# A change to a kernel

A Trainium2 kernel in raw Bass. Each change is traced through the code before it is run; then its result is given, and at the end why.

## The inputs

From the reference program:

~~~python
D_MODEL = 1024
BATCH = 1
SEQ = 256
DEPTH = 2
N_A_LAYERS = DEPTH // 2
N_B_LAYERS = DEPTH - N_A_LAYERS
A_HEADS = 8
A_HEAD_DIM = 128
A_WIDTH = A_HEADS * A_HEAD_DIM
A_CONV = 4
A_CHUNK = 64
B_HEADS = 16
B_GROUPS = 2
B_HPG = B_HEADS // B_GROUPS
B_HEAD_DIM = 64
B_WIDTH = B_HEADS * B_HEAD_DIM
N_BRANCH = 3
L_CMP = 32
CMP_STRIDE = 16
CMP_HIDDEN = 256
L_SLC = 64
N_SEL = 16
WINDOW = 512
Q_BLOCK = 64
NUM_BUCKETS = 32
MAX_DISTANCE = 128
EPS = 1e-6
NEG_INF = -1e30
SEL_BOOST = 1e9
CHUNK = 64
N_MIXERS = 2
N_SB_LAYERS = (DEPTH + 1) // 2
N_RG_LAYERS = DEPTH // 2
SB_HEADS = 16
SB_HEAD_DIM = D_MODEL // SB_HEADS
Q_BLOCK_2 = 128
RG_WIDTH = D_MODEL
RG_BLOCKS = 16
RG_BLOCK_DIM = RG_WIDTH // RG_BLOCKS
RG_CONV = 4
RG_C = 8.0
D_FF = 4 * D_MODEL
_drawn_inputs = setup_inputs
def setup_inputs(seed=0):
    out = dict(first_inputs(seed))
    for name, value in second_inputs(seed + 1).items():
        if name != "x":
            out[name + "_2"] = value
    return out
def setup_inputs(seed=0):
    import zlib
    import numpy as np
    out = dict(_drawn_inputs(seed))
    spreads = {}
    factors = {'rel_bias': 4.528,
     'ada_b': 2.994,
     'norm_g': 6.985,
     'a_onorm_g': 8.0,
     'kv_norm_g': 8.0,
     'cmp_pos_k': 8.0,
     'cmp_pos_v': 8.0,
     'cmp_k_w1': 4.197,
     'cmp_k_w2': 4.169,
     'norm_mix_2': 5.027,
     'norm_mlp_2': 3.659,
     'rg_conv_b_2': 5.342,
     'rg_b_a_2': 64.0,
     'rg_b_x_2': 49.05,
     'norm_final_2': 7.561}
    for name, (base, spread) in spreads.items():
        noise = np.random.default_rng([zlib.crc32(name.encode()), seed]).standard_normal(out[name].shape)
        drawn = base * np.exp(spread * noise) if base else spread * noise
        out[name] = __import__('jax').numpy.asarray(drawn.astype(out[name].dtype))
    for name, factor in factors.items():
        out[name] = (out[name] * factor).astype(out[name].dtype)
    return out
~~~

## The kernel

This version passes the check below. Parts that the changes do not touch are left out, as marked.

~~~python
from contextlib import ExitStack
import numpy as np
import concourse.bass as bass
from concourse import mybir
F32 = mybir.dt.float32
F32R = mybir.dt.float32r
BF16 = mybir.dt.bfloat16
ALU = mybir.AluOpType
ACT = mybir.ActivationFunctionType
AX = mybir.AxisListType.X
P = 128
T = 256
MT = T // P
D = 1024
KC = D // P
# ... lines 16 to 22 left out
BH, BG, HD = 16, 2, 64
# ... lines 24 to 26 left out
NCMP = (T - L_CMP) // CMP_STRIDE + 1
# ... lines 28 to 87 left out
def weight_blocks(I):
    out = []
    def rows(name, w, cols, k0, nk, kind="mm"):
        src = w.rearrange("(c p) n -> p c n", p=P)[:, k0:k0 + nk, cols]
        out.append((kind, name, src, nk, src.shape[2]))
# ... lines 93 to 158 left out
class Chain:
    def __init__(self, eng, sem):
        self.eng, self.sem, self.n = eng, sem, 0
    def mark(self, ins):
        ins.then_inc(self.sem, 1)
        self.n += 1
    def settle(self):
        self.eng.wait_ge(self.sem, self.n)
    def link(self, ins):
        self.mark(ins)
        self.settle()
def build(nc, I, O):
# ... lines 171 to 179 left out
    with ExitStack() as ctx:
        def sb(name, shape, dt=F32, where=ctx):
# ... lines 182 to 189 left out
        S = Semaphores()
        G = [ctx.enter_context(nc.psum_tensor(f"G{i}", [P, 512], F32)) for i in range(4)]
        TB = [ctx.enter_context(nc.psum_tensor(f"T{i}", [P, 512], F32)) for i in range(2)]
        X = [ctx.enter_context(nc.psum_tensor(f"X{i}", [P, 512], F32)) for i in range(2)]
# ... lines 194 to 224 left out
        with ExitStack() as first:
            def fsb(name, shape, dt=F32):
                return sb(name, shape, dt, first)
# ... lines 228 to 230 left out
            bias_cmp = fsb("bias_cmp", [P, MT, BH, NCMP])
# ... lines 232 to 270 left out
            with ExitStack() as b_layer:
                def bsb(name, shape, dt=F32):
                    return sb(name, shape, dt, b_layer)
                qB = bsb("qB", [P, KC, T])
                kdup = [bsb(f"kdup{i}", [P, BG, T]) for i in range(2)]
                vtok = [bsb(f"vtok{i}", [P, MT, P]) for i in range(2)]
                kc_T = bsb("kc_T", [P, BG, NCMP])
# ... lines 278 to 300 left out
                pc = bsb("pc", [P, MT, BH, NCMP])
# ... lines 302 to 367 left out
        def branch_sum(eng, ch, j):
            cs = slice(4 * j * HD, (4 * j + 4) * HD)
            for q in range(MT):
                z2 = sz[:, q, 1:3, cs].rearrange("p b (h d) -> p b h d", d=HD)
                ch.mark(eng.tensor_tensor(z2, z2, fac[:, q, 1:3, 4 * j:4 * j + 4].unsqueeze(3).to_broadcast([P, 2, 4, HD]),
                                          ALU.mult))
            ch.settle()
            for q in range(MT):
                ch.mark(eng.tensor_tensor(xn[:, q, cs], sz[:, q, 1, cs], sz[:, q, 2, cs], ALU.add))
        def add_compressed(eng, q, cs):
            return eng.tensor_tensor(xn[:, q, cs], xn[:, q, cs], sz[:, q, 0, cs], ALU.add)
        @block.sync
        def _(sp):
            sp.dma_start(params[:, :], I["params"]).then_inc(S["params_in"], 16)
            for b, (kind, _, src, nk, n) in enumerate(blocks):
# ... lines 383 to 389 left out
                sp.dma_start(slot_view(raw[s], b), src).then_inc(S[f"raw_in{s}"], 16)
# ... lines 391 to 395 left out
        def _(pool):
# ... lines 397 to 408 left out
            def ada_add(a):
# ... lines 410 to 417 left out
                if a % 2 == 1:
                    pool.wait_ge(S["ada_used"], a)
                    ch.link(nc.gpsimd.tensor_tensor(acc, acc, w[:, 0, :], ALU.add))
                    first = 1
                else:
                    ch.link(nc.gpsimd.tensor_tensor(acc, w[:, 0, :], w[:, 1, :], ALU.add))
                    first = 2
                for c in range(first, 4):
                    ins = nc.gpsimd.tensor_tensor(acc, acc, w[:, c, :], ALU.add)
# ... lines 427 to 436 left out
            for m in range(MT):
                ch.mark(nc.gpsimd.tensor_tensor(x_first[:, m], o_first[:, m],
# ... lines 439 to 467 left out
            for i, w in enumerate(("rg_w_a_2", "rg_w_x_2")):
                src = I[w][0].rearrange("(c two) i j -> two i c j", two=2)
                for half in range(2):
                    hp = slice(half * 64, half * 64 + 64)
                    pool.dma_start(wbd[i][hp, :, hp], src[half]).then_inc(S["wbd_in"], 16)
# ... lines 473 to 477 left out
        def _(act):
# ... lines 479 to 491 left out
            def square_sum(src, dst, total):
                ch.mark(nc.scalar.activation(dst, src, ACT.Square, accum_out=total))
            def root(dst, first_half, second_half, power=-0.5):
                ch.settle()
                ch.link(nc.scalar.activation(ss_half[:, :], first_half, ACT.Identity, scale=1.0 / D, bias=eps_col))
                for m in range(MT):
                    ch.mark(nc.scalar.activation(lnss[:, m:m + 1], second_half[:, m:m + 1], ACT.Ln, scale=1.0 / D,
# ... lines 499 to 501 left out
            def norm_stats(r):
# ... lines 503 to 505 left out
                for i, (m, half) in enumerate([(0, 0), (0, 1), (1, 0), (1, 1)]):
# ... lines 507 to 510 left out
                    if half == 0:
                        ch.mark(nc.scalar.activation(ss_half[:, m:m + 1], ss[:, 0, m:m + 1], ACT.Identity, scale=1.0 / D,
# ... lines 513 to 530 left out
            def transposed_hi(call, scale=None, shifted=None, after=None):
# ... lines 532 to 535 left out
                for g in range(4):
# ... lines 537 to 541 left out
                    else:
                        for c in range(2):
                            k = 2 * g + c
                            src = bank[:, c * T:(c + 1) * T]
                            if shifted is None:
                                ins = nc.scalar.activation(hT_hi[:, k, :], src, ACT.Copy, scale=scale(k))
                            else:
                                ins = nc.scalar.activation(hT_hi[:, k, :], src, ACT.Identity,
# ... lines 550 to 577 left out
            nc.scalar.activation(bias_cmp[:, :, :, :].rearrange("p q h n -> p q n h"),
# ... lines 579 to 644 left out
            for hg in range(2):
# ... lines 646 to 656 left out
                if hg == 1:
                    act.wait_ge(S["o1_sb"], 1)
                    for m in range(MT):
                        for h in range(4):
                            ch.mark(nc.scalar.activation(tpair[0][:, 0, 0:P], osb[:, m, h * P:(h + 1) * P], ACT.Square,
# ... lines 662 to 713 left out
            for i in range(2):
                for g in range(BG):
                    src = tpair[0][g * HD:(g + 1) * HD, i, :]
                    ch.mark(nc.scalar.activation(tok2[i][0:HD, g, :], src, ACT.Copy))
                    ins = nc.scalar.activation(tok2[i][HD:P, g, 0:T - 1], src[:, 1:T], ACT.Copy)
                    if (i, g) != (1, 1):
                        ch.mark(ins)
            ins.then_inc(S["fm_out"], 1)
            for br in range(2):
                act.wait_ge(S["kv_raw"], 2 + br)
                bank = X[(f0 + 1 + br) % 2]
                for m in range(MT):
                    ins = nc.scalar.activation(vtok[br][:, m, :], bank[:, T + m * P:T + (m + 1) * P], ACT.Copy,
                                               scale=rstd[:, m:m + 1])
                    ch.mark(ins)
                split_for(m0 + 1 + br)
                for g in range(BG):
                    for half in range(2):
                        ins = nc.scalar.activation(kdup[br][half * HD:(half + 1) * HD, g, :],
                                                   tpair[1][g * HD:(g + 1) * HD, br, :], ACT.Copy)
                        if (g, half) != (1, 1):
                            ch.mark(ins)
# ... lines 736 to 749 left out
            for f in range(4):
                m = first_mm["b_q"] + f
                act.wait_ge(S["w_used"], m + 1)
                nc.scalar.activation(qB[:, 2 * f:2 * f + 2, :], X[(f0 + f) % 2][:, :].rearrange("p (c t) -> p c t", c=2),
# ... lines 754 to 761 left out
            for b in range(Z_TANH):
# ... lines 763 to 767 left out
                if b == 2:
                    act.wait_ge(S["cmp_kv"], 1)
                    for half in range(2):
                        ins = nc.scalar.activation(kc_T[half * HD:(half + 1) * HD, :, :],
                                                   TB[0][0:HD, 0:BG * NCMP].rearrange("p (g n) -> p g n", g=BG), ACT.Copy)
                        ins.then_inc(S["cmp_k"], 1)
# ... lines 774 to 779 left out
                for t in range(MT):
                    ins = nc.scalar.activation(sz_of(b, t), G[2 * (b % 2) + t][:, :], ACT.Silu)
                    if t == 0:
                        ch.mark(ins)
                ins.then_inc(S["tm_out"], 1)
                split_for(m + 1)
            act.preload_act_table_set("exp_and_others")
            def head_exp(h):
                act.wait_ge(S["nmx"], h + 1)
                for br in range(2):
                    for q in range(MT):
                        i = 2 * br + q
                        sl_ = slice(0, P) if q == 0 else slice(P, 3 * P)
                        ins = nc.scalar.activation(pr[h % 2][:, br, sl_], pr[h % 2][:, br, sl_], ACT.Exp,
                                                   bias=nmx[:, h % 2, i:i + 1], accum_out=esum[:, h, br, q:q + 1])
                        if i < 3:
                            ch.mark(ins)
                ins.then_inc(S["p_ready"], 1)
            def z_tanh(i):
                j, t = Z_TANH + i // 2, i % 2
                if t == 0:
                    act.wait_ge(S["tile0"], 4 + j + 1)
                else:
                    act.wait_ge(S["w_used"], first_mm["b_z"] + 2 * j + 2)
                nc.scalar.activation(sz_of(j, t), G[2 + t][:, :], ACT.Tanh, scale=0.5).then_inc(S["tanh"], 1)
            m = first_mm["b_z"] + 2 * Z_TANH
            split_for(m)
            head_exp(0)
            z_tanh(0)
            z_tanh(1)
            split_for(m + 1)
            head_exp(1)
            for h in range(BH):
                if h in Z_TILES:
                    z_tanh(2 + Z_TILES.index(h))
                act.wait_ge(S["p_tr"], h + 1)
                if h >= 2:
                    act.wait_ge(S["o_head"], h - 1)
                nc.scalar.activation(pT[h % 2][:, 0, :], TB[0][:, 0:384], ACT.Copy).then_inc(S["pT0"], 1)
                if h in Z_SPLITS:
# ... lines 820 to 829 stand in the diff
            y1_hi(1)
            log_exp_tables()
            m = first_mm["b_out"]
            split_for(m)
            split_for(m + 1)
            for n in range(2):
                if n == 1:
                    split_for(m + 2)
                    act.wait_ge(S["w_used"], m + 3)
                    x_hi("sb", 0)
                    split_for(m + 3)
                    act.wait_ge(S["w_used"], m + 4)
                    x_hi("sb", 1)
                for t in range(MT):
                    cs = slice(n * 512, (n + 1) * 512)
                    act.wait_ge(S["x_ready"], XR[2] - 3 + 2 * n + t)
                    ch.settle()
                    square_sum(xres[:, t, cs], tpair[0][:, :, :].rearrange("p c t -> p (c t)"), ss[:, n, t:t + 1])
                    act.wait_ge(S["x_gain"], 2 * n + t + 1)
                    square_sum(xn[:, t, cs], tpair[1][:, :, :].rearrange("p c t -> p (c t)"), ss_g[:, n, t:t + 1])
            root(rstd[:, :], ss[:, 0, :], ss[:, 1, :]).then_inc(S["rstd"], 1)
            act.wait_ge(S["r_parts"], 1)
            root(rstd_sq[:, :], ss_g[:, 0, :], ss_g[:, 1, :]).then_inc(S["rstd"], 1)
            act.wait_ge(S["r_row"], 2)
            nc.scalar.activation(r_row[:, :], TB[0][:, 0:T], ACT.Copy).then_inc(S["r_row_sb"], 1)
            f0 = 19
            for f in range(8):
                split_for(first_mm["sb_qk"] + f)
            for b in range(2):
                m = first_mm["sb_v"] + 2 * b
                split_for(m)
                act.wait_ge(S["w_used"], m + 2)
                for t in range(MT):
                    ins = nc.scalar.activation(vS[:, t, b * 512:(b + 1) * 512], G[2 * (b % 2) + t][:, :], ACT.Copy,
                                               scale=r_sb[:, t:t + 1])
                    if t == 0:
                        ch.mark(ins)
                ins.then_inc(S["tm_out"], 1)
                split_for(m + 1)
# ... lines 869 to 924 left out
            def rg_sigmoids(c):
                act.wait_ge(S["rg_gates"], c + 1)
                for k in (2 * c, 2 * c + 1):
                    for dst, bank, b in ((rr, G[c % 2], "rg_ba"), (ii, G[2 + c % 2], "rg_bx")):
                        ins = nc.scalar.activation(dst[:, k, :], bank[:, (k % 2) * T:(k % 2 + 1) * T], ACT.Sigmoid,
                                                   bias=param(b)[:, k:k + 1])
                        if (k, b) != (2 * c + 1, "rg_bx"):
                            ch.mark(ins)
# ... lines 933 to 936 left out
                for k in (2 * c, 2 * c + 1):
                    ch.mark(nc.scalar.activation(th[:, k, :], rr[:, k, :], ACT.Tanh, scale=sl8[:, k:k + 1]))
            def rg_logs(c):
# ... lines 940 to 945 left out
                for k in (2 * c, 2 * c + 1):
                    ch.mark(nc.scalar.activation(rr[:, k, :], rr[:, k, :], ACT.Exp, scale=nsl8[:, k:k + 1]))
# ... lines 948 to 980 left out
        def _(dve):
# ... lines 982 to 997 left out
            def ada_sum():
# ... lines 999 to 1007 left out
                for c in range(4):
# ... lines 1009 to 1011 left out
                    else:
                        if c == 0:
                            dve.wait_ge(S["ada_used"], a)
                        ins = nc.vector.scalar_tensor_tensor(acc, w[:, c, :], csil[:, k:k + 1], acc, ALU.mult, ALU.add)
# ... lines 1016 to 1023 left out
            def modulation(layer):
                dve.wait_ge(S["ada_cols"], layer + 1)
                ch.mark(nc.vector.tensor_tensor(mod_tmp[:, :], X[0][:, 8:16], param(f"ada_scale{layer}"), ALU.add))
                ch.mark(nc.vector.tensor_tensor(mod_shift[layer][:, :], X[0][:, 0:8], param(f"ada_shift{layer}"), ALU.add))
                ch.settle()
                nc.vector.scalar_tensor_tensor(mod_scale[layer][:, :], mod_tmp[:, :], 1.0, param(f"norm_g{layer}"),
                                               ALU.add, ALU.mult).then_inc(S["mod"], 1)
# ... lines 1031 to 1046 left out
            def shifted_lo(call, layer):
                for g in range(4):
                    dve.wait_ge(S["hT_hi"], 4 * TR[call] + g + 1)
                    for c in range(2):
                        k = 2 * g + c
                        ch.mark(nc.vector.tensor_scalar(tpair[g % 2][:, c, :], TR_BANK[g][:, c * T:(c + 1) * T],
                                                        mod_scale[layer][:, k:k + 1], mod_shift[layer][:, k:k + 1],
                                                        ALU.mult, ALU.add))
# ... lines 1055 to 1083 left out
            ch.mark(nc.vector.tensor_scalar(bay[:, :, 0:8], ba[:, :, 0:8], -1.0, None, ALU.mult))
            ch.mark(nc.vector.tensor_tensor(bay[:, :, 8:16], ba[:, :, 8:16],
                                            param("dt_bias").unsqueeze(1).to_broadcast([P, MT, AH]), ALU.add))
# ... lines 1087 to 1097 left out
            def norm_factors():
# ... lines 1099 to 1101 left out
                nc.vector.scalar_tensor_tensor(cj[:, :, :], lnk, 0.5, gcs[:, 0:2, :], ALU.mult, ALU.add).then_inc(S["ge"], 1)
                ch.link(nc.vector.scalar_tensor_tensor(ge[:, :, :], lnk, -0.5, gcs[:, 0:2, :], ALU.mult, ALU.add))
# ... lines 1104 to 1106 left out
            for f in range(12):
# ... lines 1108 to 1114 left out
                for k in range(CONV):
                    for c in range(2):
                        acc = cacc[f % 2][:, c, :]
                        src = xpad[f % 2][:, c, k:k + T]
                        wk = wconv[:, k, 2 * f + c:2 * f + c + 1]
                        if k == 0:
                            ins = nc.vector.tensor_scalar(acc, src, wk, None, ALU.mult)
                        else:
                            ins = nc.vector.scalar_tensor_tensor(acc, src, wk, acc, ALU.mult, ALU.add)
                        if (k, c) != (CONV - 1, 1):
                            ch.mark(ins)
# ... lines 1126 to 1137 left out
            def spread_arg(dst, bank, m, hg, mask):
                for h in range(4):
                    ins = nc.vector.scalar_tensor_tensor(dst[:, h, :], quad(bank)[:, h, :],
                                                         cj[:, m, 4 * hg + h:4 * hg + h + 1], const(mask),
                                                         ALU.subtract, ALU.add)
                ins.then_inc(S["dec_arg"], 1)
            def gate_row_0(i):
# ... lines 1145 to 1147 left out
                nc.vector.tensor_tensor(gate_bc[0][:, cs], X[1][:, :], gate_bc[0][:, cs], ALU.add).then_inc(S["gate_sb"], 1)
# ... lines 1149 to 1156 left out
            for hg in range(2):
# ... lines 1158 to 1232 left out
                ch.mark(nc.vector.tensor_tensor(osl[0], quad(G[1]), bc4(rq[:, 0, hs]), ALU.mult))
# ... lines 1234 to 1237 left out
                ch.mark(nc.vector.tensor_tensor(osl[1], quad(X[0]), bc4(eg[:, 1, hs]), ALU.mult))
                dve.wait_ge(S["o1"], hg + 1)
                ch.settle()
                ch.link(nc.vector.tensor_tensor(osl[1], osl[1], quad(TB[1]), ALU.add))
# ... lines 1242 to 1244 left out
            for m in range(MT):
                ch.mark(nc.vector.tensor_tensor(xn[:, m, 512:D], osb[:, m, 512:D], osb[:, m, 512:D], ALU.mult))
            ch.settle()
            for m in range(MT):
                ins = nc.vector.tensor_reduce(onn3[:, m, 4:8], xn[:, m, 512:D].rearrange("p (h d) -> p h d", h=4), AX, ALU.add)
                if m == 0:
                    ch.mark(ins)
# ... lines 1252 to 1254 left out
            for m in range(MT):
                for h in range(4, AH):
# ... lines 1257 to 1259 left out
                    if h < AH - 1:
                        ch.mark(ins)
# ... lines 1262 to 1264 left out
            def gate_row_1():
                dve.wait_ge(S["gate_rows"], 3)
                for i in range(2):
                    cs = slice(i * 512, (i + 1) * 512)
                    nc.vector.tensor_tensor(gate_bc[1][:, cs], X[i][:, :], gate_bc[1][:, cs], ALU.add).then_inc(S["gate_sb"], 1)
# ... lines 1270 to 1280 left out
            def residual(n, stage, pair, gate=None):
                cs = slice(n * 512, (n + 1) * 512)
                for m in range(MT):
# ... lines 1284 to 1291 left out
                    nc.vector.tensor_tensor(xres[:, m, cs], xres[:, m, cs], added, ALU.add).then_inc(S["x_ready"], 1)
# ... lines 1293 to 1324 left out
            for i, w in enumerate(("pos_k", "pos_v")):
                for g in range(BG):
                    base = tok2[i][:, g, :]
                    for c in range(0, 16, 8):
                        src = base[:, 2 * c:2 * c + 16 * NCMP].rearrange("p (n x) -> p x n", x=16)[:, 0:16:2, :]
                        dst = win[i][:, c:c + 8, g, :]
                        ins = nc.vector.tensor_tensor(dst, src, param(w)[:, c:c + 8].unsqueeze(2).to_broadcast([P, 8, NCMP]),
                                                      ALU.add)
                        if (g, c) != (1, 8):
                            ch.mark(ins)
                ins.then_inc(S["win"], 1)
            dve.wait_ge(S["fm_out"], 15)
            shifted_lo("h1", 1)
            m = first_mm["b_gate"]
            split_for(m)
            dve.wait_ge(S["tanh"], 1)
            ch.link(nc.vector.tensor_scalar(gsig[:, :, :, :], gsig[:, :, :, :], 0.5, 0.5, ALU.mult, ALU.add))
            late = gsig[:, :, :, BH // 2:BH]
            ch.mark(nc.vector.tensor_scalar(late, late, 0.5, None, ALU.mult))
            for i in range(2):
                dve.wait_ge(S["win_hi"], i + 1)
                nc.vector.tensor_tensor(win_lo[i][:, :, :], win[i][:, :, :, :].rearrange("p c g n -> p c (g n)"),
                                        win_hi[i][:, :, :].bitcast(F32), ALU.subtract).then_inc(S["win_lo"], 1)
            for m in range(first_mm["b_q"], first_mm["b_z"]):
                split_for(m)
            for b in range(Z_TANH):
                split_for(first_mm["b_z"] + 2 * b)
                split_for(first_mm["b_z"] + 2 * b + 1)
            dve.wait_ge(S["cmp_rep"], 1)
            for g in range(BG):
                nc.vector.tensor_tensor(vbd[g][:, :, :],
                                        TB[1][0:8 * NCMP, 128 + g * HD:128 + (g + 1) * HD].unsqueeze(1)
                                        .to_broadcast([8 * NCMP, 8, HD]),
                                        const("blockmask")[0:8 * NCMP, :].unsqueeze(2)
                                        .to_broadcast([8 * NCMP, 8, HD]), ALU.mult).then_inc(S["vbd"], 1)
            def scores(h):
                dve.wait_ge(S["s_head"], h + 1)
                if h >= 2:
                    dve.wait_ge(S["p_tr"], h - 1)
                for br in range(2):
                    for q in range(MT):
                        i = 2 * br + q
                        cs, ts = (slice(0, P), slice(P, T)) if q == 0 else (slice(P, 3 * P), slice(0, T))
                        ch.mark(nc.vector.tensor_tensor_reduce(pr[h % 2][:, br, cs], G[br][:, cs], toep[:, h, ts], 1.0, -BIG,
# ... lines 1369 to 1374 stand in the diff
                    src = X[h2 % 2][:, :].rearrange("p (h b q d) -> p q b h d", h=2, b=2, q=MT)[:, q]
                    dst = sz[:, q, 1:3, h2 * P:(h2 + 1) * P].rearrange("p b (h d) -> p b h d", h=2)
                    ins = nc.vector.tensor_tensor(dst, dst, src, ALU.mult)
                    if q == 0:
                        ch.mark(ins)
                ins.then_inc(S["o_used"], 1)
            def factors(j):
                hs = slice(4 * j, 4 * j + 4)
                dve.wait_ge(S["p_ready"], 4 * j + 4)
                for q in range(MT):
                    for br in range(2):
                        ch.mark(nc.vector.tensor_copy(sums[:, q, 1 + br, hs], esum[:, hs, br, q]))
                ch.settle()
                ch.link(nc.vector.reciprocal(fac[:, :, 1:3, hs], sums[:, :, 1:3, hs]))
                nc.vector.tensor_tensor(fac[:, :, 1:3, hs], fac[:, :, 1:3, hs], gsig[:, :, 1:3, hs], ALU.mult)\
                    .then_inc(S["fac"], 1)
            def z_silu(i):
                j, t = Z_TANH + i // 2, i % 2
# ... lines 1393 to 1411 stand in the diff
                nc.vector.tensor_tensor(flat, flat, cfac.unsqueeze(2).to_broadcast([P, MT * BH, NCMP]), ALU.subtract)\
                    .then_inc(S["c_arg"], 1)
            def c_scale():
                dve.wait_ge(S["c_exp"], 1)
                ch.link(nc.vector.tensor_reduce(cmx[:, :, :], pc[:, :, :, :], AX, ALU.add))
                ch.link(nc.vector.tensor_scalar(cmx[:, :, :], cmx[:, :, :], 1e-30, None, ALU.max))
                ch.link(nc.vector.reciprocal(fac[:, :, 0, :], cmx[:, :, :]))
                ch.link(nc.vector.tensor_tensor(cmx[:, :, :], fac[:, :, 0, :], gsig[:, :, 0, :], ALU.mult))
                nc.vector.tensor_tensor(flat, flat, cfac.unsqueeze(2).to_broadcast([P, MT * BH, NCMP]), ALU.mult)\
                    .then_inc(S["c_arg"], 1)
            def c_gated(q):
                dve.wait_ge(S["c_out"], q + 1)
                for g in range(BG):
                    dst = sz[:, q, 0, g * 512:(g + 1) * 512]
                    ins = nc.vector.tensor_tensor(dst, dst, G[2 + g][:, :], ALU.mult)
                    if g == 0:
                        ch.mark(ins)
                ins.then_inc(S["c_used"], 1)
            def y1_lo(half):
                for g in (2 * half, 2 * half + 1):
                    dve.wait_ge(S["hT_hi"], 4 * TR["y1"] + g + 1)
                    nc.vector.tensor_tensor(hT_lo[:, 2 * g:2 * g + 2, :], Y1_BANK[g][:, :].rearrange("p (c t) -> p c t", c=2),
                                            hT_hi[:, 2 * g:2 * g + 2, :].bitcast(F32), ALU.subtract).then_inc(S["hT_lo"], 1)
            scores(0)
            m = first_mm["b_z"] + 2 * Z_TANH
            split_for(m)
            z_silu(0)
            z_silu(1)
            scores(1)
            split_for(m + 1)
            gate_row_1()
            for h in range(BH):
                dve.wait_ge(S["p_tr"], h + 1)
                if h >= 2:
                    dve.wait_ge(S["o_head"], h - 1)
                nc.vector.tensor_copy(pT[h % 2][:, 1, :], TB[1][:, 0:384]).then_inc(S["pT1"], 1)
                if h in Z_TILES:
                    z_silu(2 + Z_TILES.index(h))
                if h + 2 < BH:
                    scores(h + 2)
                if h in Z_SPLITS:
                    split_for(first_mm["b_z"] + 8 + Z_SPLITS.index(h))
                if h >= 2 and h % 2 == 0:
                    if h == 2:
                        dve.wait_ge(S["tm_out"], 4)
                    if h == 10:
                        dve.wait_ge(S["z_out"], 6)
                    gated_heads(h // 2 - 1)
# ... lines 1460 to 1475 stand in the diff
            factors(3)
            dve.wait_ge(S["fac"], 4)
            branch_sum(nc.vector, ch, 3)
            ch.settle()
            dve.wait_ge(S["c_used"], 2)
            for q in range(MT):
                add_compressed(nc.vector, q, slice(768, D)).then_inc(S["xn_ready"], 1)
            y1_lo(1)
            project("b_out", 10, "sb", gate_bc[1])
            dve.wait_ge(S["rstd"], RSTD["sb"])
            both = rstd[:, :].unsqueeze(1).to_broadcast([P, 2, MT])
            ch.link(nc.vector.tensor_tensor(ss_g[:, :, :], ss_g[:, :, :], both, ALU.mult))
            nc.vector.tensor_tensor(ss_g[:, :, :], ss_g[:, :, :], both, ALU.mult).then_inc(S["r_parts"], 1)
            dve.wait_ge(S["rstd"], RSTD["sb2"])
            nc.vector.tensor_tensor(r_sb[:, :], rstd[:, :], rstd_sq[:, :], ALU.mult).then_inc(S["r_parts"], 1)
            dve.wait_ge(S["x_gain"], 4)
            for m in range(MT):
                for half in range(2):
                    cs = slice(half * 512, (half + 1) * 512)
                    nc.vector.tensor_scalar(xres[:, m, cs], xn[:, m, cs], rstd[:, m:m + 1], None, ALU.mult)\
                        .then_inc(S["x_ready"], 1)
            dve.wait_ge(S["r_row_sb"], 2)
            for f in range(8):
                dve.wait_ge(S["w_used"], first_mm["sb_qk"] + f + 1)
                dst = (qS if f < 4 else kS)[:, 2 * (f % 4):2 * (f % 4) + 2, :]
                nc.vector.scalar_tensor_tensor(dst, X[(19 + f) % 2][:, :].rearrange("p (c t) -> p c t", c=2),
                                               HD ** -0.5 if f < 4 else 1.0,
                                               r_row[:, :].unsqueeze(1).to_broadcast([P, 2, T]),
                                               ALU.mult, ALU.mult).then_inc(S["fm_out"], 1)
                split_for(first_mm["sb_qk"] + f)
            for b in range(4):
                split_for(first_mm["sb_v"] + b)
            def z_first(h):
                dve.wait_ge(S["z_head"], h + 1)
                if h >= 2:
                    dve.wait_ge(S["z_sum"], h - 1)
                nc.vector.tensor_scalar(es[h % 2][:, :, :], G[h % 4][:, 0:384].rearrange("p (c n) -> p c n", c=3), 30.0,
                                        None, ALU.min).then_inc(S["z_min"], 1)
            def z_second(h):
# ... lines 1515 to 1517 left out
            def sb_out(g):
                dve.wait_ge(S["sb_pv"], 4 * g + 4)
                for q in range(MT):
                    src = X[g % 2][:, :].rearrange("p (h q d) -> p q h d", h=4, q=MT)[:, q]
                    dst = xn[:, q, g * T:(g + 1) * T].rearrange("p (h d) -> p h d", h=4)
                    ins = nc.vector.tensor_copy(dst, src)
# ... lines 1524 to 1534 left out
            def mlp_dve(layer):
# ... lines 1536 to 1557 left out
                for i in range(4):
# ... lines 1559 to 1564 left out
                    nc.vector.scalar_tensor_tensor(xres[:, m, cs], G[2 * m + n_][:, :], rstd_sq[:, m:m + 1], xres[:, m, cs],
                                                   ALU.mult, ALU.add).then_inc(S["x_ready"], 1)
# ... lines 1567 to 1573 left out
            ch.mark(nc.vector.tensor_scalar(nsl8[:, :], param("lam"), -1.0, None, ALU.mult))
# ... lines 1575 to 1589 left out
            def conv(f):
                dve.wait_ge(S["fm_out"], f0 + f + 1)
                for k in range(CONV):
                    for c in range(2):
                        kc = 2 * f + c
                        acc = xc[:, kc, :]
                        src = xp2[f % 2][:, c, k:k + T]
                        if k == 0:
                            ins = nc.vector.tensor_scalar(acc, src, wconv[:, k, kc:kc + 1], param("rg_conv_b")[:, kc:kc + 1],
                                                          ALU.mult, ALU.add)
                        else:
                            ins = nc.vector.scalar_tensor_tensor(acc, src, wconv[:, k, kc:kc + 1], acc, ALU.mult, ALU.add)
                        if (k, c) != (CONV - 1, 1):
                            ch.mark(ins)
# ... lines 1604 to 1610 left out
            def rg_scan(c):
# ... lines 1612 to 1615 left out
                for k in (2 * c, 2 * c + 1):
                    ch.mark(nc.vector.tensor_tensor_scan(den[:, k, :], rr[:, k, :], ii[:, k, :], 0.0, ALU.mult, ALU.add))
# ... lines 1618 to 1652 left out
        def _(pe):
# ... lines 1654 to 1657 left out
            def passes(out, lhs, rhs, first, last, shared=False):
                (lh, ll), (rh, rl) = lhs, rhs
                dt32(out, lh, rh, start=first, stop=False, skip_group_check=shared)
# ... lines 1661 to 2010 left out
                if n == 0:
                    ada_columns(1, 20)
            pe.wait_ge(S["mod"], 2)
            turn_block(X[0], "kv")
            for br in range(2):
                bank = X[(1 + br) % 2]
                if br == 1:
                    pe.wait_ge(S["kv_raw"], 1)
                _, hi, lo = take()
                for k in range(KC):
                    passes(bank[:, 0:T], (hi[:, k, 0:P], lo[:, k, 0:P]), hT(k), k == 0, k == KC - 1)
                if br == 0:
                    pe.wait_ge(S["rstd"], RSTD["kv"])
                    row_of(rstd)
                for m in range(MT):
                    for k in range(KC):
                        ins = passes(bank[:, T + m * P:T + (m + 1) * P], hT(k, m), (hi[:, k, P:T], lo[:, k, P:T]),
                                     k == 0, k == KC - 1)
                ins.then_inc(S["w_used"], 1)
            pe.wait_ge(S["r_row_sb"], 1)
            transposes("h1")
            few_columns("h1", 3 * BH)
            for f in range(4):
                if f >= 2:
                    pe.wait_ge(S["fm_out"], 15 + f - 1)
                feature_block(X[(15 + f) % 2])
            pe.wait_ge(S["tanh"], 1)
            pe.wait_ge(S["x_ready"], XR[1])
            for i in range(2):
                pe.wait_ge(S["win_lo"], i + 1)
                for half in range(2):
                    _, hi, lo = take()
                    for c in range(8):
                        k = 8 * half + c
                        ins = passes(G[2 + i][0:BG * NCMP, 0:CMP_HID], (win_hi[i][:, k, :], win_lo[i][:, k, :]),
                                     (hi[:, c, :], lo[:, c, :]), k == 0, k == 15)
                    ins.then_inc(S["w_used"], 1)
            def half_rows(h):
                return slice((h % 2) * HD, (h % 2 + 1) * HD)
# ... lines 2050 to 2064 stand in the diff
                    pe.wait_ge(S["tm_out"], 2 + b - 1)
                token_blocks(G[2 * (b % 2):2 * (b % 2) + 2], between=first_scores if b == 3 else None)
                if b == 0:
                    pe.wait_ge(S["cmp_rows"], 2)
                    for i in range(2):
                        for j in range(2):
                            rows_ = BG * NCMP
                            ins = transpose(TB[i][:, j * rows_:(j + 1) * rows_], hid_rows[i][:, j * P:(j + 1) * P],
                                            ident[0:rows_, 0:rows_])
                    ins.then_inc(S["cmp_T"], 1)
                if b == 1:
                    pe.wait_ge(S["cmp_in"], 48)
                    pe.wait_ge(S["cmp_hid"], 1)
                    for j in range(2):
                        ins = dt32(TB[0][0:HD, 0:BG * NCMP], cw2[0][:, j, :], hid[0][:, j, :], start=(j == 0), stop=(j == 1))
                    ins.then_inc(S["cmp_kv"], 1)
                    pe.wait_ge(S["cmp_hid"], 2)
                    for g in range(BG):
                        for j in range(2):
                            ins = dt32(TB[1][0:NCMP, g * HD:(g + 1) * HD], hid[1][:, j, g * NCMP:(g + 1) * NCMP], cw2[1][:, j, :],
                                       start=(j == 0), stop=(j == 1))
                    ins.then_inc(S["cmp_kv"], 1)
                if b == 2:
                    pe.wait_ge(S["cmp_v"], 1)
                    for g in range(BG):
                        ins = dt32(TB[1][0:8 * NCMP, 128 + g * HD:128 + (g + 1) * HD], rep[:, :], vc[:, g, :], start=True, stop=True)
# ... lines 2091 to 2097 stand in the diff
                if p % 4 == 0:
                    z_split.append(take()[1:])
                if p % 8 in (0, 2):
                    pe.wait_ge(S["z_out"], 2 * (p // 8) + m + 1)
                hi, lo = z_split[-1]
                for c in (2 * pair, 2 * pair + 1):
                    k = 4 * half + c
                    ins = passes(G[2 + m][:, :], hT(k, m), (hi[:, c, :], lo[:, c, :]), k == 0, k == KC - 1)
                if (half, m, pair) == (1, 0, 1):
                    ins.then_inc(S["tile0"], 1)
# ... lines 2108 to 2124 stand in the diff
                                        pc[:, q, 8 * g:8 * g + 8, :].rearrange("p h n -> p (h n)"), ident)
                ins.then_inc(S["c_tr"], 1)
            def c_out(q):
                pe.wait_ge(S["c_trs"], 1)
                if q == 1:
                    pe.wait_ge(S["c_used"], 1)
                for g in range(BG):
                    ins = dt32(G[2 + g][:, :], pcT[:, (2 * q + g) * P:(2 * q + g + 1) * P],
                               vbd[g][:, :, :].rearrange("p h d -> p (h d)"), start=True, stop=True)
                ins.then_inc(S["c_out"], 1)
            def weights_T(h):
                pe.wait_ge(S["p_ready"], h + 1)
                if h >= 1:
                    pe.wait_ge(S["pT0"], h)
                    pe.wait_ge(S["pT1"], h)
                for br in range(2):
                    for i in range(3):
                        piece = TB[br][:, i * P:(i + 1) * P], pr[h % 2][:, br, i * P:(i + 1) * P], ident
                        ins = transpose(*piece) if h < 8 else dt32(*piece, start=True, stop=True)
                ins.then_inc(S["p_tr"], 1)
            def head_out(h):
                pe.wait_ge(S["pT0"], h + 1)
                pe.wait_ge(S["pT1"], h + 1)
                if h % 2 == 0 and h >= 4:
                    pe.wait_ge(S["o_used"], h // 2 - 1)
                if h == 0:
                    pe.wait_ge(S["gate_sb"], 4)
                g = h // 8
                gs_ = slice(g * HD, (g + 1) * HD)
                bank = X[(h // 2) % 2]
                for br in range(2):
                    o = (h % 2) * T + br * P
                    dt32(bank[:, o:o + HD], pT[h % 2][:, br, 0:P], vtok[br][:, 0, gs_], start=True, stop=True)
                    dt32(bank[:, o + HD:o + P], pT[h % 2][:, br, P:2 * P], vtok[br][:, 0, gs_], start=True, stop=False)
                    ins = dt32(bank[:, o + HD:o + P], pT[h % 2][:, br, 2 * P:3 * P], vtok[br][:, 1, gs_], start=False, stop=True)
                ins.then_inc(S["o_head"], 1)
            def y1_transposes(half):
                for m in range(MT):
                    if half == 0:
                        pe.wait_ge(S["y_parts"], m + 1)
                    else:
                        pe.wait_ge(S["y_parts"], MT + m + 1)
                        pe.wait_ge(S["xn_ready"], XN["y1"] - 1 + m)
                    for g in (2 * half, 2 * half + 1):
                        for c in range(2):
                            k = 2 * g + c
                            ins = transpose(Y1_BANK[g][:, c * T + m * P:c * T + (m + 1) * P], xn[:, m, k * P:(k + 1) * P], ident)
                        if m == MT - 1:
                            ins.then_inc(S["tr_done"], 1)
            for h in range(BH):
                weights_T(h)
                if h < 8:
                    z_piece(2 * h)
                if h + 2 < BH:
# ... lines 2179 to 2194 stand in the diff
            token_blocks(G[2:4], "y1", between=y1_second)
            pe.wait_ge(S["hT_lo"], 4 * TR["y1"] + 4)
            token_blocks(G[0:2], turn="sb")
            def sb_row():
                pe.wait_ge(S["r_parts"], 2)
                row_of(r_sb)
            turn_block(X[1], "sb")
            feature_block(X[0], between=sb_row)
            for f in range(2, 8):
                pe.wait_ge(S["fm_out"], 19 + f - 1)
                feature_block(X[(19 + f) % 2])
            for b in range(2):
                token_blocks(G[2 * b:2 * b + 2])
            pe.wait_ge(S["fm_out"], 27)
            pe.wait_ge(S["tm_out"], 7)
            def z_scores(h):
                if h >= 4:
                    pe.wait_ge(S["w_exp"], h - 3)
                r = half_rows(h)
                bank = G[h % 4]
                dt32(bank[:, 0:T], kS[r, h // 2, 0:P], qS[r, h // 2, :], start=True, stop=True, skip_group_check=True)
                dt32(bank[:, T:3 * P], kS[r, h // 2, P:T], qS[r, h // 2, P:T], start=False, stop=True,
                     skip_group_check=True)
                diagonal = bank[:, 0:3 * P].rearrange("p (c n) -> p c n", c=3)[:, 0:3:2, :]
                dt32(diagonal, sb_mask[:, 0:P], sb_mask[:, P:3 * P].rearrange("p (c n) -> p c n", c=2), start=False, stop=True,
                     skip_group_check=True).then_inc(S["z_head"], 1)
            def z_sums(h):
                pe.wait_ge(S["z_sp"], h + 1)
                bank, sp_ = G[h % 4], es[h % 2]
                dt32(bank[:, 0:3 * P], const("suffix"), sp_[:, :, :].rearrange("p c n -> p (c n)"), start=False, stop=True,
                     skip_group_check=True)
                dt32(bank[:, P:2 * P], const("neg_ones"), sp_[:, 2, :], start=False, stop=True,
                     skip_group_check=True).then_inc(S["z_sum"], 1)
            def sb_pv(h):
                pe.wait_ge(S["w_exp"], h + 1)
                if h % 4 == 0 and h >= 8:
                    pe.wait_ge(S["sb_out"], 2 * (h // 4 - 1))
                bank, w = X[(h // 4) % 2], ws[h % 2]
                o = (h % 4) * P
# ... lines 2234 to 2348 left out
    ins = {k: nc.dram_tensor(f"in_{k}", v.shape, mybir.dt.from_np(v.dtype), kind="ExternalInput").ap()
           for k, v in arrays.items()}
# ... lines 2351 to 2354 left out
~~~

## The check

Each version is built for the chip and then run in the instruction-level simulator with its race detector on. The run must end, and the outputs must be finite and agree with the reference within bounds. A version can fail by a data race, a semaphore race, a deadlock, NaN or inf, wrong values, a read of memory that it has not written, or a refusal by the build. The simulator fills memory that was never written with NaN and refuses most reads of bytes that still belong to an earlier tile.

## Change 1, to the kernel above

~~~diff
--- before.py
+++ after.py
@@ -820,10 +820,10 @@
                     split_for(first_mm["b_z"] + 8 + Z_SPLITS.index(h))
                 if h + 2 < BH:
                     head_exp(h + 2)
-                if h == 10:
+                if h == 9:
                     act.wait_ge(S["c_arg"], 1)
                     nc.scalar.activation(pc[:, :, :, :], pc[:, :, :, :], ACT.Exp).then_inc(S["c_exp"], 1)
-                if h == 12:
+                if h == 11:
                     act.wait_ge(S["c_tr"], 1)
                     nc.scalar.activation(pcT, G[2][0:8 * NCMP, :], ACT.Copy).then_inc(S["c_trs"], 1)
             y1_hi(0)
@@ -1369,6 +1369,16 @@
                                                                ALU.add, ALU.max, mx[:, h % 2, i:i + 1]))
                 ch.settle()
                 nc.vector.tensor_scalar(nmx[:, h % 2, :], mx[:, h % 2, :], -1.0, None, ALU.mult).then_inc(S["nmx"], 1)
+                if h < 8:
+                    c_scores(h)
+            def c_scores(first):
+                dve.wait_ge(S["c_score"], first + 1)
+                for h in (first, first + 8):
+                    ins = nc.vector.tensor_tensor(pc[:, :, h, :], G[h // 8][:, 3 * P:3 * P + MT * NCMP]
+                                                  .rearrange("p (q n) -> p q n", q=MT), bias_cmp[:, :, h, :], ALU.add)
+                    if h < 8:
+                        ch.mark(ins)
+                ins.then_inc(S["c_bias"], 1)
             def gated_heads(h2):
                 dve.wait_ge(S["o_head"], 2 * h2 + 2)
                 for q in range(MT):
@@ -1393,19 +1403,10 @@
                 dve.wait_ge(S["tanh"], 2 + i)
                 nc.vector.scalar_tensor_tensor(sz_of(j, t), sz_of(j, t), 1.0, G[2 + t][:, :], ALU.add, ALU.mult)\
                     .then_inc(S["z_out"], 1)
-            def c_scores():
-                dve.wait_ge(S["c_score"], 2)
-                for q in range(MT):
-                    for odd in range(2):
-                        src = G[2 + odd][:, q * 8 * NCMP:(q + 1) * 8 * NCMP].rearrange("p (h n) -> p h n", h=8)
-                        ins = nc.vector.tensor_tensor(pc[:, q, odd:BH:2, :], src, bias_cmp[:, q, odd:BH:2, :], ALU.add)
-                        if (q, odd) != (1, 1):
-                            ch.mark(ins)
-                ins.then_inc(S["c_bias"], 1)
             flat = pc[:, :, :, :].rearrange("p q h n -> p (q h) n")
             cfac = cmx[:, :, :].rearrange("p q h -> p (q h)")
             def c_shift():
-                dve.wait_ge(S["c_bias"], 1)
+                dve.wait_ge(S["c_bias"], 8)
                 ch.settle()
                 ch.link(nc.vector.tensor_reduce(cmx[:, :, :], pc[:, :, :, :], AX, ALU.max))
                 ch.link(nc.vector.tensor_scalar(cmx[:, :, :], cmx[:, :, :], 0.1 * NEG, None, ALU.max))
@@ -1460,16 +1461,14 @@
                     if h % 4 == 0:
                         factors(h // 4 - 1)
                 if h == 9:
-                    c_scores()
+                    c_shift()
                 if h == 10:
-                    c_shift()
-                if h == 11:
                     c_scale()
-                if h == 13:
+                if h == 12:
                     dve.wait_ge(S["tm_out"], 5)
                     dve.wait_ge(S["z_out"], 2)
                     c_gated(0)
-                if h == 14:
+                if h == 13:
                     c_gated(1)
             y1_lo(0)
             gated_heads(BH // 2 - 1)
@@ -2050,15 +2049,26 @@
             def scores(h):
                 if h >= 1:
                     pe.wait_ge(S["nmx"], h)
+                    pe.wait_ge(S["c_bias"], min(h, 8))
                 r, g = half_rows(h), h // 8
                 for br in range(2):
                     bank = G[br]
                     dt32(bank[:, 0:P], qB[r, h // 2, 0:P], kdup[br][r, g, 0:P], start=True, stop=True)
                     ins = dt32(bank[:, P:3 * P], qB[r, h // 2, P:T], kdup[br][r, g, :], start=True, stop=True)
                 ins.then_inc(S["s_head"], 1)
+                if h < 8:
+                    c_scores(h)
+            def c_scores(first):
+                for h in (first, first + 8):
+                    for q in range(MT):
+                        o = 3 * P + q * NCMP
+                        ins = dt32(G[h // 8][:, o:o + NCMP], qB[half_rows(h), h // 2, q * P:(q + 1) * P],
+                                   kc_T[half_rows(h), h // 8, :], start=True, stop=True)
+                ins.then_inc(S["c_score"], 1)
             def first_scores():
                 pe.wait_ge(S["fm_out"], 19)
                 pe.wait_ge(S["tm_out"], 2 + 3)
+                pe.wait_ge(S["cmp_k"], 2)
                 scores(0)
             for b in range(4):
                 if b >= 2:
@@ -2091,7 +2101,6 @@
                     ins.then_inc(S["cmp_rep"], 1)
             scores(1)
             gate_rows(24)
-            pe.wait_ge(S["cmp_k"], 2)
             pe.wait_ge(S["vbd"], 2)
             def z_piece(p):
                 j, half, m, pair = 4 + p // 8, p // 4 % 2, p // 2 % 2, p % 2
@@ -2108,17 +2117,9 @@
                 if p % 4 == 3:
                     ins.then_inc(S["w_used"], 1)
             z_split = []
-            def c_scores():
-                pe.wait_ge(S["z_out"], 6)
-                for q in range(MT):
-                    for h in range(BH):
-                        o = (q * 8 + h // 2) * NCMP
-                        ins = dt32(G[2 + h % 2][:, o:o + NCMP], qB[half_rows(h), h // 2, q * P:(q + 1) * P],
-                                   kc_T[half_rows(h), h // 8, :], start=True, stop=True)
-                        if q == 1 and h >= BH - 2:
-                            ins.then_inc(S["c_score"], 1)
             def c_weights_T():
                 pe.wait_ge(S["c_arg"], 2)
+                pe.wait_ge(S["z_out"], 6)
                 for q in range(MT):
                     for g in range(BG):
                         ins = transpose(G[2][0:8 * NCMP, (2 * q + g) * P:(2 * q + g + 1) * P],
@@ -2179,16 +2180,14 @@
                     scores(h + 2)
                 if h < 8:
                     z_piece(2 * h + 1)
-                if h == 12:
+                if h == 11:
                     c_weights_T()
-                if h in (13, 14):
-                    c_out(h - 13)
+                if h in (12, 13):
+                    c_out(h - 12)
                 if h == BH - 1:
                     pe.wait_ge(S["nmx"], BH)
                     y1_transposes(0)
                 head_out(h)
-                if h == 8:
-                    c_scores()
             def y1_second():
                 y1_transposes(1)
             pe.wait_ge(S["c_used"], 2)
~~~

### Trace

1. The diff, hunk by hunk.
   - ACT: the `c_exp` activation on `pc` moves from h 10 to 9, and the `pcT` copy out of `G[2]` from 12 to 11.
   - DVE `scores(h)`: for h < 8 it now calls `c_scores(h)`, which reads columns 384 up of `G[0]` and `G[1]`, adds `bias_cmp`, writes `pc`, and increments `c_bias`.
   - DVE: the old `c_scores` over `G[2]`/`G[3]` goes, and `c_shift` waits `c_bias` 8 instead of 1.
   - DVE head loop: `c_shift` at 9, `c_scale` at 10, `c_gated` at 12 and 13.
   - PE `scores(h)`: adds a `c_bias` wait and, after the `s_head` increment, `c_scores(h)` into `G[0]`/`G[1]`. `first_scores` gains the `cmp_k` wait, which leaves its later place.
   - PE: the old `c_scores` goes with its `z_out` 6 wait, which moves into `c_weights_T`.
   - PE head loop: `c_weights_T` at 11, `c_out` at 12 and 13.

2. Shapes. NCMP = (256 − 32)/16 + 1 = 15. The scores of one branch fill columns 0:384. The compressed scores use o = 384 for q = 0 and 399 for q = 1, so columns 384:414, inside the 512 of one bank. DVE reads `3 * P:3 * P + MT * NCMP` = 384:414, viewed as [P, 2, 15], against `pc[:, :, h, :]` and `bias_cmp[:, :, h, :]`, both [P, 2, 15]. Each instruction has one PSUM input and one SBUF input, which VectorE may take. Head `first` lands in `G[0]` and `first + 8` in `G[1]` on both engines. Heads 0 to 15 are all covered by first = 0..7.

3. Does `start=True` on the compressed matmuls spoil the earlier scores? The Trainium skill's PSUM page says that the first-matmul flag clears status bits over the bank and not data. Every matmul in these groups is a single start/stop write, so no open partial sum exists here. The 384 score columns keep their values.

4. Are `kc_T` and `qB` written before the first use? `first_scores` waits `fm_out` 19 and now `cmp_k` 2. ACT increments `cmp_k` once for each half, at its b == 2, after `cmp_kv` 1. PE produces `cmp_kv` at b == 1, before the b == 3 call. The operands are ready and no cycle appears.

5. Reuse of columns 384:414 by the next head. PE `scores(1)` waits `nmx` 1 and `c_bias` 1; `scores(4)` waits 4; `scores(8)` and later wait 8. DVE increments `c_bias` on the second add, after reading `G[1]`. What of the first add, which reads `G[0]`? It precedes the incrementing add in VectorE's FIFO queue, and the `nmx` wait covers the four reductions. The next head's PE writes therefore follow these reads.

6. The opposite direction inside one head: what keeps PE's compressed writes away from DVE's score reads? PE runs
   `ins.then_inc(S["s_head"], 1)`
   and then, with no wait, `c_scores(h)`, whose first matmul writes `G[0][:, 384:399]`. DVE runs
   `dve.wait_ge(S["s_head"], h + 1)`
   and then `tensor_tensor_reduce(pr[...], G[br][:, cs], toep[...])` for br 0 and 1, before it reaches `dve.wait_ge(S["c_score"], first + 1)`.
   For h = 0: once `s_head` is 1, DVE may read `G[0][:, 0:128]`, then `G[0][:, 128:384]`, then `G[1]`. PE meanwhile writes `G[0]` columns 384:399 and 399:414 (head 0), then `G[1]` at the same columns (head 8). `c_score` becomes 1 only after all four writes, and DVE looks at it only after all four reductions.
   For h = 1 the `p_tr` wait in DVE `scores` does not apply (h < 2), and the pattern repeats. For h = 2..7, `p_tr` h − 1 was already required for an earlier head and says nothing about `c_score`.
   The columns are disjoint, but the bank is the same and all 128 partitions take part on both sides.

7. Does bank sharing matter with disjoint columns? The Trainium skill's PSUM page says that a TensorE write and a VectorE access to one bank and 32-partition quadrant at once is a collision even at different addresses, that the hardware does not arbitrate, and that the guard must go by bank. Both engines cover all four quadrants. TensorE starts the small writes right behind the incrementing matmul, while DVE is released by that same increment.
   Could the s_head wait still serve? It orders only the score matmuls before the reads; the compressed matmuls come after the increment in the queue. Could `c_bias` serve? It is waited at the start of the next `scores`, not between the two halves of this one. No line closes this.

8. Contrast with the printed consumers. The removed version wrote `G[2]`/`G[3]` and had DVE wait `c_score` 2, given by the last matmul into each bank. `gated_heads` waits `o_head` 2·h2 + 2, the last write to its X bank. Both finish a whole bank before another engine reads it; the new order does not.

9. Deadlock through the earlier placement. ACT at h 9 finishes `head_exp(11)` with `nmx` 12 from DVE iteration 9, then waits `c_arg` 1 from `c_shift` later in that iteration. DVE at 10 runs `scores(12)` and then `c_scale`, which needs only `c_exp`. PE at 11 has `scores(13)` released by `nmx` 13 and then waits `c_arg` 2. ACT at 11 copies after `c_tr`; PE at 12 waits `c_trs`; DVE at 12 gates; PE at 13 waits `c_used` 1. The chain moves forward and does not close on itself.

10. The `z_out` move. The first compressed write to `G[2]` is now `c_weights_T`, and its `z_out` 6 wait stands before the transposes. `c_out(0)` into `G[3]` follows it on PE. `c_shift` waits `c_bias` 8 and settles the chain before reading `pc`. These places are ordered.

11. Weighing. The one fault is step 6: for heads 0 to 7, PE writes `G[0]` and `G[1]` while DVE may read the same banks, with no semaphore between. It arises first at head 0, before any compressed result is used. Values look right, space is fine and no wait cycle appears. The forecast is a PSUM bank conflict reported as a data race.

Verdict before the run: it fails with a data race (chance of passing: 8 in 100).

### Result

The version failed with a data race.

~~~text
PsumBankConflict: PSUM bank conflict (core 0): DVE READ(G0) and the earlier PE WRITE(G0) both use PSUM bank 0, partitions 0-31, and nothing orders them: the earlier instruction is PE instruction #2339 and engine DVE is only synchronized with PE instructions through #2337.
Prior Instruction I-6456 :  PE Matmult out=[dt.float32@G0_set+399:[[512, 128], [1, 15]]] in=[dt.float32@sb_kc_T_set:[[30, 64], [1, 15]], dt.float32@sb_qB_set+128:[[2048, 64], [1, 128]]] start_tensor_calc=True stop_tensor_calc=True tile_size=(64, 128) tile_position=(0, 0) 
Current Instruction I-2853 : DVE TENSOR_TENSOR_REDUCE_ADD_MAX wait:S[s_head]>=1 out=[dt.float32@sb_pr0_set:[[768, 128], [1, 128]], dt.float32@sb_mx_set:[[8, 128], [1, 1]]] in=[dt.float32@G0_set:[[512, 128], [1, 128]], dt.float32@sb_toep_set+128:[[4096, 128], [1, 128]], -300000000000000000000000000000000000000, 1] isa_opcode=174 verify=True op_name=TENSOR_TENSOR_REDUCE_ADD_MAX rd1_en=True subdim=0 shape=CustomDveShape.TTSS imm2=0.0 row=1 perf_max=0 stateful=False 
  F
~~~

## Trying a fix

Step 6 found this fault. PE #2339 is head 0's `q = 1` compressed matmul, writing `G0` from column 399; DVE's wait `s_head >= 1` orders it only through #2337, before its read of `G0` columns 0:128. The bank must be complete before `s_head` rises.

~~~diff
--- before.py
+++ after.py
@@ -1373,5 +1373,4 @@
                     c_scores(h)
             def c_scores(first):
-                dve.wait_ge(S["c_score"], first + 1)
                 for h in (first, first + 8):
                     ins = nc.vector.tensor_tensor(pc[:, :, h, :], G[h // 8][:, 3 * P:3 * P + MT * NCMP]
@@ -2056,7 +2055,7 @@
                     dt32(bank[:, 0:P], qB[r, h // 2, 0:P], kdup[br][r, g, 0:P], start=True, stop=True)
                     ins = dt32(bank[:, P:3 * P], qB[r, h // 2, P:T], kdup[br][r, g, :], start=True, stop=True)
+                if h < 8:
+                    ins = c_scores(h)
                 ins.then_inc(S["s_head"], 1)
-                if h < 8:
-                    c_scores(h)
             def c_scores(first):
                 for h in (first, first + 8):
@@ -2065,5 +2064,5 @@
                         ins = dt32(G[h // 8][:, o:o + NCMP], qB[half_rows(h), h // 2, q * P:(q + 1) * P],
                                    kc_T[half_rows(h), h // 8, :], start=True, stop=True)
-                ins.then_inc(S["c_score"], 1)
+                return ins
             def first_scores():
                 pe.wait_ge(S["fm_out"], 19)
~~~

For heads 0 to 7 the last compressed matmul now raises `s_head`, so PE has finished both banks before DVE reads them, and `c_bias` with `nmx` guards the next writes. `s_head` still rises once a head, `c_score` is no longer needed, and no wait is added. The remaining risk is a fault hidden behind the first: the earlier writes of `pc` and `pcT` could meet a user in a left-out line. The printed order supports a pass. Chance of passing: 85 in 100.

The patched version passed the check.

The run confirms that the built version passes with `s_head` on the last compressed matmul; it was not run on a chip. The patch cures the fault and keeps the change's placement, giving up only the overlap of a head's compressed matmuls with DVE's reductions. "The bank must be complete before `s_head` rises" is too strong: a PE wait on `nmx` h + 1 before `c_scores(h)` would also order them. The hunks were not tested singly, and that wait was not run.

## Why change 1 failed

The Trainium skill's PSUM page decides the case: the guard goes by bank and quadrant, whatever the columns. Before the change these products went to `G[2]`/`G[3]`, and DVE waited `c_score` 2 before reading. On a chip any overlap raises `PSUM_COLLISION` and can return wrong reads; whether timing makes these overlap was not run.

The trace in hindsight. The forecast was right. Steps 6 and 7 decided it and hold: step 6 found the missing order between the compressed matmuls and DVE's reductions, and step 7 gave the bank rule that makes disjoint columns no defence. Step 4 rested partly on left-out lines for which count of `fm_out` covers `qB`, and step 9 on other unseen waits. The failing run's message stands at head 0, so it could not test the no-deadlock finding of step 9 or the `z_out` order of step 10. The patched version keeps those lines, and its pass supports both in the simulator.

To carry over. When a change adds matmuls into spare columns of a PSUM bank that another engine reads in the same partition quadrants, check that the semaphore releasing that reader is incremented by the last matmul into those quadrants of the bank, by a later one or by a drain behind it, not by the last one into the columns it reads first; otherwise another wait or a barrier has to order the added matmuls and the reads, whichever of the two comes first.
